# A change to a kernel

A Trainium2 kernel in raw Bass. Each change is traced through the code before it is run; then its result is given, and at the end why.

## The inputs

From the reference program:

~~~python
D_MODEL = 1024
BATCH = 1
SEQ = 256
DEPTH = 1
HEAD_DIM = 64
SB_HEADS = 4
DSA_HEADS = 4
NSA_HEADS = 4
BRANCH_WIDTH = 4 * HEAD_DIM
IDX_HEADS = 4
IDX_DIM = 64
DSA_TOPK = 256
CMP_LEN = 32
CMP_STRIDE = 16
CMP_HIDDEN = 128
SEL_LEN = 64
SEL_TOPN = 16
WINDOW = 512
N_MEM = 256
MEM_HEADS = 4
MEM_HEAD_DIM = 64
D_FF = ((8 * D_MODEL + 3 * 256 - 1) // (3 * 256)) * 256
Q_BLOCK = 128
ROPE_THETA = 10000.0
RMS_EPS = 1e-6
FORCED_SCORE = 1e4
IN_SPLITS = (
    ('q_a', SB_HEADS * HEAD_DIM), ('k_a', SB_HEADS * HEAD_DIM), ('v_a', SB_HEADS * HEAD_DIM),
    ('q_b', DSA_HEADS * HEAD_DIM), ('k_b', HEAD_DIM), ('v_b', HEAD_DIM),
    ('q_idx', IDX_HEADS * IDX_DIM), ('k_idx', IDX_DIM), ('w_idx', IDX_HEADS),
    ('q_c', NSA_HEADS * HEAD_DIM), ('k_cmp', HEAD_DIM), ('v_cmp', HEAD_DIM),
    ('k_sel', HEAD_DIM), ('v_sel', HEAD_DIM), ('k_win', HEAD_DIM), ('v_win', HEAD_DIM),
    ('g_c', NSA_HEADS * 3),
    ('g_merge', 3 * D_MODEL),
)
FOX_HEADS = 8
def setup_inputs(seed=0):
    out = dict(first_inputs(seed))
    for name, value in second_inputs(seed + 1).items():
        if name != "x":
            out[name + "_2"] = value
    return out
def setup_inputs(seed=0):
    import zlib
    import numpy as np
    out = dict(_drawn_inputs(seed))
    spreads = {}
    factors = {'cmp_pos_k': 8.0,
     'cmp_pos_v': 3.814,
     'norm_mem_q': 8.0,
     'norm_mem_kv': 6.516,
     'q_norm_gain_2': 8.0,
     'k_norm_gain_2': 8.0,
     'fox_out_gain_2': 8.0,
     'ret_out_gain_2': 8.0}
    for name, (base, spread) in spreads.items():
        noise = np.random.default_rng([zlib.crc32(name.encode()), seed]).standard_normal(out[name].shape)
        drawn = base * np.exp(spread * noise) if base else spread * noise
        out[name] = __import__('jax').numpy.asarray(drawn.astype(out[name].dtype))
    for name, factor in factors.items():
        out[name] = (out[name] * factor).astype(out[name].dtype)
    return out
~~~

## The kernel

This version passes the check below. Parts that the changes do not touch are left out, as marked.

~~~python
from contextlib import ExitStack
import numpy as np
import concourse.bass as bass
from concourse import mybir
F32 = mybir.dt.float32
F32R = mybir.dt.float32r
ALU = mybir.AluOpType
ACT = mybir.ActivationFunctionType
X = mybir.AxisListType.X
P = 128
T = 256
NT = T // P
D = 1024
KD = D // P
HD = 64
# ... lines 16 to 20 left out
TOPK = min(256, T // 4)
CMP_LEN, CMP_STRIDE, CMP_HIDDEN = 32, 16, 128
NC = (T - CMP_LEN) // CMP_STRIDE + 1
W_COLS = 256
# ... lines 25 to 30 stand in the diff
QA, KA, VA, QB, KB, VB, QI, KI, WI, QC, KCMP, VCMP, KSEL, VSEL, KWIN, VWIN, GC, GM = np.cumsum(
    [0, 256, 256, 256, 256, 64, 64, 256, 64, 4, 256, 64, 64, 64, 64, 64, 64, 12]).tolist()
PROJ = GM
TAIL = PROJ - 8 * 256
FQ, FK, FV, FOG, FF, RQ, RK, RV, RG = np.cumsum([0, 512, 512, 512, 512, 8, 512, 512, 512]).tolist()
# ... lines 36 to 41 left out
COL_AT = dict(norm_mix=0, norm_mem_kv=8, norm_mem_q=16, norm_ffn=24, b_ada=32, pos_k=80, pos_v=96,
# ... lines 43 to 71 left out
GAIN = {0: "norm_mix", 1: "norm_mem_kv", 2: "norm_mem_q", 3: "norm_ffn"}
def plan():
    blocks = [("proj", j) for j in range(9)] + [("gate", j) for j in range(12)]
# ... lines 75 to 84 left out
    where = {b: s for s, b in enumerate(blocks)}
    table, raw, split_to, round_to = [], [], [0], [0]
    def add(*step):
        table.append(step)
    def split(upto):
        rounds(upto)
        while split_to[0] <= min(upto, len(blocks) - 1):
            add("residue", split_to[0])
            split_to[0] += 1
    def rounds(upto):
# ... lines 95 to 98 left out
    def evac(s):
        if blocks[s][0] == "ffn_in":
            add("scale", s)
            hidden.append(s)
        add("evac", s)
    hidden = []
    def block(*b, evac_now=True, ahead=True, hidden_first=False, between=None):
        s = where[b]
        split(s)
        if between:
            add("block", s, 0)
            steps(between)
            add("block", s, 1)
        else:
            add("block", s)
        if hidden and hidden_first:
            add("hidden", hidden.pop(0))
        if ahead:
            split(s + 2)
        if hidden and not hidden_first:
            add("hidden", hidden.pop(0))
        if evac_now and b[0] not in ("up", "out", "mem_o", "ffn_out", "out2", "mlp_out"):
            evac(s)
    def steps(some):
        for step in some:
            if step[0] in ("split", "rounds"):
                (split if step[0] == "split" else rounds)(where[step[1:]])
            else:
                if step[0] == "cmp_product" and step[2] == 0:
                    raw.append(("cmp_w1", step[1]))
                add(*step)
                if step[0] == "pv" and step[1] in UNIT_ENDS:
                    add("o_group", UNIT_ENDS[step[1]])
# ... lines 132 to 142 left out
    def rstd(n):
        add("ssq_cols", n)
        add("rstd", n)
        if n != 2:
            add("diag", n)
# ... lines 148 to 162 left out
    def more_ada():
        for j in ada:
            raw.append(("ada", j))
            add("ada", j)
            return
    raw.append(("split", 0))
    raw.append(("split", 1))
# ... lines 170 to 175 left out
    split(2)
    for c in range(4):
        add("ssq", 0, c)
    block("proj", 0, evac_now=False, ahead=False)
    sum_squares(0)
    block("proj", 1, evac_now=False)
    block("proj", 2, evac_now=False)
    rstd(0)
    for s in range(3):
        evac(s)
    block("proj", 3)
    add("rstd_row", 0)
    add("turn_qk", 0)
    block("proj", 4)
    add("turn_qk", 1)
    block("proj", 5)
    add("stick", 0), add("stick", 1)
    add("rope1", 1)
    block("proj", 6)
    steps([("suffix", 0), ("rope1", 0)])
    block("proj", 7, between=[("suffix", 1)])
    steps([("pv_stick", 0), ("stick", 2)])
    block("proj", 8)
    steps([("pv_stick", 1), ("stick", 3)])
    block("gate", 0, ahead=False, between=[("turn_qk", 4), ("turn_tail",), ("rounds", "gate", 2)])
    steps([("suffix", 2), ("split", "gate", 2), ("turn_qk", 5), ("gates_c",), ("rope1", 2)])
    block("gate", 1, ahead=False, between=[("suffix", 3)])
# ... lines 203 to 226 stand in the diff
    split(where["out", 0])
    add("merge", 1, 2), add("merge", 1, 3)
    block("up", 1, ahead=False)
    rounds(where["out", 1])
    add("merge", 2, 0), add("merge_sum", 0), add("merge", 2, 1), add("merged_lo", 0)
    add("merge", 2, 2), add("merge", 2, 3), add("merge_sum", 1)
    split(where["out", 1])
# ... lines 234 to 244 left out
    block("out", 3, ahead=False, between=[("ssq_cols", 1), ("rstd", 1), ("diag", 1), ("split", "mem_q")])
    residual(0, 2)
    block("mem_k", ahead=False, evac_now=False)
    sum_squares(2)
    split(where["mem_v",])
    add("rstd_row", 1)
    evac(where["mem_k",])
    block("mem_q", ahead=False, between=[("ssq_cols", 2), ("rstd", 2), ("split", "mem_o")])
    rounds(where["ffn_in", 0])
    add("mem_v", 0)
    for u in range(12, 16):
        add("scores", u)
    add("mem_v", 1)
    add("mem_v", 2)
    split(where["ffn_in", 0])
    evac(where["mem_v",])
    for u in range(12, 16):
        add("turn_p", u)
    add("pv", 12), add("pv", 13)
    add("o_mem", 0)
    add("pv", 14), add("pv", 15)
    add("o_mem", 1)
    add("turn_mem", 0), add("turn_mem", 1)
    split(where["ffn_in", 1])
    block("mem_o", ahead=False)
    residual(1, 3)
    parts = {"first": table}
    table = parts["ffn"] = []
# ... lines 273 to 280 stand in the diff
    evac(where["ffn_in", 1])
    for i in range(1, 11):
        block("ffn_in", 2 * i)
        if i == 1:
# ... lines 285 to 289 left out
        block("ffn_in", 2 * i + 1)
# ... lines 291 to 301 left out
    shifted(5, where["proj2", 0])
    after = {0: [], 1: [("rope2", 0)], 2: [("diag", 4)], 3: [("rstd_row", 4), ("rope2", 1)],
# ... lines 304 to 309 left out
             11: [("ret_pv", 2), ("ret_pv", 3), ("scores", 16), ("scores", 17), ("o_group", 8)],
             12: [("turn_p", 16), ("turn_p", 17), ("scores", 18), ("scores", 19), ("mix", 0, 0)]}
    inside = {10: [("turn_fox", i) for i in range(4)], 11: [("turn_fox", i) for i in range(4, 8)]}
    for j in range(13):
        if j:
            block("proj2", j, between=inside.get(j))
# ... lines 316 to 319 left out
    block("proj2", 13, between=[("pv", 16), ("pv", 17)])
    steps([("turn_p", 18), ("turn_p", 19), ("scores", 20), ("scores", 21), ("mix_scale", 0, 0)])
    block("proj2", 14, between=[("pv", 18), ("pv", 19)])
    steps([("turn_p", 20), ("turn_p", 21), ("scores", 22), ("scores", 23), ("mix_scale", 0, 1), ("mix_tanh", 0),
           ("mix_gate", 0, 0), ("ada_bias", 12, 20), ("mod", 1)])
    block("proj2", 15, between=[("pv", 20), ("pv", 21), ("mix_gate", 0, 1), ("mix", 1, 0)])
    steps([("turn_p", 22), ("turn_p", 23), ("mix_scale", 1, 0)])
# ... lines 327 to 357 left out
UNITS = [("b", t, hp) for t in range(NT) for hp in range(2)] + [("c", t, h) for t in range(NT) for h in range(4)]
# ... lines 359 to 377 left out
FF_BLOCK = PROJ2_BLOCKS.index((FF, FH))
# ... lines 379 to 383 left out
def columns_of(w):
# ... lines 385 to 388 left out
    for name, at in COL_AT.items():
        rows = np.reshape(source[name], (-1, P))
        out[:, at:at + rows.shape[0]] = rows.transpose()
    return out
def weight_stream(w):
    _, blocks, _, raw_order = plan()
# ... lines 395 to 398 left out
    def ffn_in(j):
# ... lines 400 to 403 left out
    up = np.reshape(w["w_up"][0], (-1, D))
    of = dict(
        proj=lambda j: columns(w["w_in"][0], 256 * j, min(256, PROJ - 256 * j)),
        gate=lambda j: columns(w["w_in"][0], GM + 256 * j),
        mem_k=lambda j: columns(w["w_mem_kv"][0], 0), mem_v=lambda j: columns(w["w_mem_kv"][0], 256),
        mem_q=lambda j: columns(w["w_mem_q"][0], 0), mem_o=lambda j: whole_rows(w["w_mem_o"][0], 0),
        up=lambda j: whole_rows(up, j), out=lambda j: whole_rows(w["w_out"][0], j), ffn_in=ffn_in,
        ffn_out=lambda j: whole_rows(w["w_ffn_out"][0], j),
        proj2=lambda j: columns(w["w_in_2"][0], *PROJ2_BLOCKS[j]),
# ... lines 413 to 415 left out
    stream = np.zeros((len(raw_order), P, BLOCK), np.float32)
    for i, what in enumerate(raw_order):
        b = blocks[what[1]] if what[0] == "split" else what
# ... lines 419 to 421 left out
def two_blocks_kernel(nc, d, stream, consts_dram, out_dram):
    parts, blocks, where, raw_order = plan()
    table = [step for part in parts.values() for step in part]
    with ExitStack() as ctx:
        names = {}
        def sb(stack, name, shape, dt=F32):
            return stack.enter_context(nc.sbuf_tensor("sb_" + name, shape, dt))
        def sem(name):
            if name not in names:
# ... lines 431 to 438 stand in the diff
        ones = sb(ctx, "ones", [P, P])
        weigh = sb(ctx, "weigh", [P, KD, 2])
        mod = sb(ctx, "mod", [P, 48])
        neg_max = sb(ctx, "neg_max", [P, 24, 2])
        mem_scale = sb(ctx, "mem_scale", [P, NT])
        u_hi = sb(ctx, "u_hi", [P, KD, T], F32R)
        u_lo = sb(ctx, "u_lo", [P, KD, T], F32R)
        work = sb(ctx, "work", [P, NT * 2 * FH * AUG])
        rstd_bc = sb(ctx, "rstd_bc", [P, 3, T])
        masked = sb(ctx, "masked", [P, 2, 512])
        prob = sb(ctx, "prob", [P, 2, 512])
        prob_t = sb(ctx, "prob_t", [P, 2, 512])
        const = sb(ctx, "const", [P, DECAY_AT])
        scale1 = sb(ctx, "scale1", [P, 2, KD])
        c_row = sb(ctx, "c_row", [P, D])
        mean_square = sb(ctx, "mean_square", [P, 7, NT])
        summed = sb(ctx, "summed", [P, 2, T])
        rstd = sb(ctx, "rstd", [P, 7, NT])
        mhalf = sb(ctx, "mhalf", [P, NT * FH])
# ... lines 458 to 463 stand in the diff
        s = ExitStack()
        merged_hi, merged_lo = scope(s, ("merged_hi", [P, KD, T], F32R), ("merged_lo", [P, KD, T], F32R))
# ... lines 466 to 474 stand in the diff
                first, ("gates", [P, 24, T]), ("qk_t", [P, 14, T]), ("km_t", [P, 2, T]), ("vm", [P, 2, T]),
                ("sel_neg", [P, NT, T]), ("cmp_in", [P, 2, 256]), ("kc_bd", [P, 2, 16]),
                ("w2k", [P, 2, HD]), ("w2v", [P, HD]), ("hid_x", [P, 2, 16]), ("hid_t", [P, 2, 16]),
# ... lines 478 to 480 left out
        merged = qk_t[:, 4:12, :].rearrange("p (c m) t -> p c (m t)", c=4)
        first.close()
        ff = ExitStack()
# ... lines 484 to 490 stand in the diff
        mixed, = scope(s, ("mixed", [P, 2, 2, KD // 2, T], F32R))
        s.close()
        ret_t, fox_t, proj2, gains, logit, soft, fstat, decays = scope(
            second, ("ret_t", [P, 2 * RH, T]), ("fox_t", [P, 2 * FH, T]), ("proj2", [P, NT, PROJ2]),
# ... lines 495 to 497 left out
        banks = [ctx.enter_context(nc.psum_tensor(f"bank{b}", [P, 512], F32)) for b in range(8)]
        filled = [sem(f"bank{b}_filled") for b in range(8)]
        freed = [sem(f"bank{b}_freed") for b in range(8)]
        raw_loaded = [sem(f"raw{r}_loaded") for r in range(RAW)]
# ... lines 502 to 507 left out
        diag = prob[:, 0, 0:T].rearrange("p (t q) -> p t q", t=NT)
# ... lines 509 to 519 left out
        ret_rows = [proj2[:, t, RK:RK + 512] for t in range(NT)]
# ... lines 521 to 523 left out
        def width(s):
            b = blocks[s]
            if b[0] == "proj":
                return min(256, PROJ - 256 * b[1])
            return PROJ2_BLOCKS[b[1]][1] if b[0] == "proj2" else 256
        def shaped(flat, what, s=None):
            kind = what[0]
            if kind in ("up", "out", "ffn_out", "out2", "mlp_out", "mem_o"):
                return flat.rearrange("p (k n) -> p k n", k=2)
            if kind == "cmp_w1":
                return flat.rearrange("p (k n) -> p k n", k=16)
            if kind == "ada":
# ... lines 536 to 541 stand in the diff
            eng.wait_ge(raw_loaded[i % RAW], 16 * (i // RAW + (i % RAW > 1)))
            return raw[:, i % RAW, :]
        lease, uses, fills = {}, [0] * 8, [0] * 8
        turn_of = {"stream": 0, "score": 0, "turn": 0}
        POOL = {"stream": (0, 1), "score": (4, 5), "turn": (6, 7)}
        def wait_filled(eng, key):
            b, n, _ = lease[key]
# ... lines 549 to 552 left out
        def wait_evacuated(eng, key):
            b, _, n = lease[key]
            eng.wait_ge(freed[b], n)
        used_at = {}
        def wait_used(eng, s):
            at = used_at[s]
            if at[0] == "block_used":
                eng.wait_ge(sem("block_used"), at[1])
            else:
                wait_filled(eng, at[0])
# ... lines 563 to 566 left out
        def gain_col(n, k):
            if n < 5:
                at = COL_AT[GAIN[n]] + k
                return cols[:, at:at + 1]
            return scale1[:, n - 5, k:k + 1]
        def u_of(n):
            if n == 6:
                return wide_hi[:, :, 0:T], wide_lo[:, :, 0:T]
            return (mem_t_hi, mem_t_lo) if n == 1 else (u_hi, u_lo)
# ... lines 576 to 581 left out
        def source_of(n):
            return mem_t if n == 1 else h
        block = ctx.enter_context(nc.Block())
        @block.tensor
        def _(pe):
# ... lines 587 to 596 left out
            def stay_warm(ps, n):
                for _ in range(n):
# ... lines 599 to 615 left out
                    nc.tensor.matmul(out, a_hi, b_lo, start=False, stop=False, skip_group_check=True)
                    last = nc.tensor.matmul(out, a_lo, b_hi, start=False, stop=(k == KD - 1), skip_group_check=True)
                return last
            def weights(s):
# ... lines 620 to 626 stand in the diff
                ps = banks[lease[key][0]] if cut else claim(key, bank)
                w_hi, w_lo = weights(s)
                if ready is not None:
                    for k in half(KD, cut):
# ... lines 631 to 635 left out
                for t in half(NT, cut):
# ... lines 637 to 640 left out
            def by_feature(s, key, bank, x_hi, x_lo, ready=None, cut=None):
                ps = banks[lease[key][0]] if cut else claim(key, bank)
                w_hi, w_lo = weights(s)
                if ready is not None:
                    for k in half(KD, cut):
                        ready(k)
                        last = step([ps[:, m * T:m * T + T] for m in range(2)], k, (
                            [(w_hi[:, k, m * P:m * P + P], w_lo[:, k, m * P:m * P + P]) for m in range(2)],
                            [(x_hi[:, k, :], x_lo[:, k, :])] * 2))
                    return last
                for m in half(2, cut):
                    f = slice(m * P, m * P + P)
                    last = product(ps[:, m * T:m * T + T], [
                        (w_hi[:, k, f], w_lo[:, k, f], x_hi[:, k, :], x_lo[:, k, :]) for k in range(KD)])
                return last
            def accumulate(s, cut, group, x_hi, x_lo, k0, first, last_one):
# ... lines 657 to 659 left out
                for c in half(4, cut):
# ... lines 661 to 675 left out
            def take(s, cut=None):
                kind, j = blocks[s][0], blocks[s][-1]
                key = ("block", s)
                if kind == "proj2" and PROJ2_BLOCKS[j][0] == FF:
                    ps = claim(key, "stream")
                    w_hi, w_lo = weights(s)
                    last = product(ps[0:FH, 0:T], [
                        (w_hi[:, k, :], w_lo[:, k, :], u_hi[:, k, :], u_lo[:, k, :]) for k in range(KD)])
                elif kind == "proj" and j == 8:
                    ps = claim(key, "stream")
                    w_hi, w_lo = weights(s)
                    last = product(ps[0:TAIL, 0:T], [
                        (w_hi[:, k, :], w_lo[:, k, :], u_hi[:, k, :], u_lo[:, k, :]) for k in range(KD)])
                elif kind in ("proj", "proj2"):
                    n = 0 if kind == "proj" else 5
                    bank = j if kind == "proj" and j < 4 else j + 1 if kind == "proj2" and j < 3 else "stream"
                    ready = half_of_first if s == 1 else split_of(n) if j == (kind == "proj2") else None
                    last = by_token(s, key, bank, u_hi, u_lo, width(s), ready, cut)
# ... lines 694 to 704 stand in the diff
                    return up(s, j, cut)
                else:
                    if kind == "out":
                        if j == 0:
# ... lines 709 to 711 left out
                    elif kind == "out2":
                        wait_evacuated(pe, ("turn_mixed", j))
                        part = mixed[:, int(j < 2)]
                        args = (part[:, 0], part[:, 1], 2 * (j % 2), j == 2, j == 1)
                    elif kind == "mem_o":
# ... lines 717 to 719 left out
                        args = (mem_t_hi, mem_t_lo, 0, True, True)
# ... lines 721 to 724 left out
                    last, key = accumulate(s, cut, kind, *args)
                    if not args[4] and cut != 0:
# ... lines 727 to 729 left out
                if cut == 0:
# ... lines 731 to 734 left out
            def mlp_in(s, j, cut):
# ... lines 736 to 757 left out
            def mem_v(i):
# ... lines 759 to 772 left out
            def up(s, j, cut):
                w_hi, w_lo = weights(s)
                x_hi, x_lo = (turned_hi, turned_lo) if j == 0 else (u_hi[:, 2 * j:, :], u_lo[:, 2 * j:, :])
                for c in half(4, cut):
                    ps = claim(("up", j, c), c)
                    if c == 0:
                        wait_evacuated(pe, ("turn_o", j))
# ... lines 780 to 787 left out
            def split_of(n):
                def ready(k):
                    if n == 0 and k % 2 == 0:
                        pe.wait_ge(sem("first_lo"), k // 2 + 1)
                    pe.wait_ge(sem(f"u{n}_lo"), k + 1)
                return ready
# ... lines 794 to 799 left out
            def raw_product(n, k):
# ... lines 801 to 807 left out
                pe.wait_ge(sem(f"raw{n}_lo"), k + 1)
# ... lines 809 to 818 left out
                last.then_inc(sem(f"raw{n}_used"), 1)
            def ssq_cols(n, c=None):
# ... lines 821 to 837 left out
            def rstd_row(n):
                ps = claim(("rstd_row", n), "turn")
                pe.wait_ge(sem(f"diag{n}"), 1)
                fill(nc.tensor.matmul(ps[:, 0:T], ones[:, :], diag.rearrange("p t q -> p (t q)"),
                                      start=True, stop=True), ("rstd_row", n))
            def turn_qk(i):
                ps = claim(("turn_qk", i), "turn")
                kind = TURNS[i][0]
                if kind in ("QA", "KA"):
                    wait_evacuated(pe, ("block", where["proj", 0 if kind == "QA" else 1]))
                else:
                    pe.wait_ge(sem("rope_done"), {"QC": 3, "KSW": 4, "QI": 1, "KIB": 2, "QB": 2}[kind])
                at = {"QA": QA, "KA": KA, "QC": QC, "QI": QI, "QB": QB}
# ... lines 851 to 860 left out
            def turn_tail():
                ps = claim(("turn_tail",), "turn")
                wait_evacuated(pe, ("block", where["proj", 8]))
# ... lines 864 to 867 left out
            def stick(hd):
                ps = claim(("stick", hd), "score")
                if hd == 0:
                    wait_evacuated(pe, ("turn_qk", 0))
                    wait_evacuated(pe, ("turn_qk", 1))
# ... lines 873 to 884 left out
            def pv_stick(hd):
                pe.wait_ge(sem("exp_done"), hd + 1)
                if hd == 0:
                    claim(("o", 0), O_BANK[0])
                    wait_evacuated(pe, ("block", where["proj", 2]))
# ... lines 890 to 896 left out
            def index(t):
                n = P * (t + 1)
                for i in range(2):
                    ps = claim(("index", t, i), "score")
                    if t == 0 and i == 0:
                        wait_evacuated(pe, ("turn_qk", 4))
                        wait_evacuated(pe, ("turn_qk", 5))
# ... lines 904 to 908 left out
            def turn_cmp(i):
# ... lines 910 to 912 left out
                else:
                    wait_evacuated(pe, ("block", where["proj", 7]))
# ... lines 915 to 918 left out
            def cmp_product(i, part):
# ... lines 920 to 936 left out
            def cmp_scores():
                wait_evacuated(pe, ("cmp_kv",))
                wait_evacuated(pe, ("turn_qk", 2))
                ps = claim(("cmp_scores",), "score")
                both = kc_bd[:, :, :].rearrange("p a n -> p (a n)")
                for t in range(NT):
                    for m in range(2):
                        at = 16 * (4 * t + 2 * m)
# ... lines 945 to 947 left out
            def turn_cmp_p():
# ... lines 949 to 953 left out
            def cmp_pv():
                wait_evacuated(pe, ("turn_cmp_p",))
# ... lines 956 to 960 left out
            def scores(u):
# ... lines 962 to 964 left out
                if u == 4:
                    wait_evacuated(pe, ("turn_qk", 3))
                if u == 0:
                    wait_evacuated(pe, ("turn_qk", 6))
# ... lines 969 to 991 left out
            def turn_p(u):
                kind, t, _ = UNITS[u]
# ... lines 994 to 999 left out
            def pv(u):
# ... lines 1001 to 1005 left out
                if u == 12:
                    wait_evacuated(pe, ("block", where["mem_v",]))
                if u == 16:
                    wait_evacuated(pe, ("block", where["proj2", PROJ2_LAST[FV]]))
                wait_evacuated(pe, ("turn_p", u))
                for m in range(2):
                    at = HD * {"b": 4 * t + 2 * i + m, "c": 2 * i + m, "mem": 4 * t + 2 * i + m, "fox": 2 * i + m}[kind]
# ... lines 1013 to 1022 left out
            def turn_o(c):
# ... lines 1024 to 1039 left out
            def forget():
                ps = claim(("forget",), "turn")
                wait_evacuated(pe, ("block", where["proj2", FF_BLOCK]))
# ... lines 1043 to 1071 left out
            def ret_scores(hd):
# ... lines 1073 to 1075 left out
                ps = claim(("ret_scores", hd), "score")
# ... lines 1077 to 1080 left out
            def ret_pv(hd):
                wait_evacuated(pe, ("ret_scores", hd))
                if hd == 0:
                    claim(("o", 8), O_BANK[8])
                    claim(("o", 9), O_BANK[9])
                    wait_evacuated(pe, ("block", where["proj2", PROJ2_LAST[RV]]))
                w, c = prob[:, hd % 2, :], RV + RD * hd
                o0, o1 = (banks[O_BANK[8 + t]][:, RD * hd:RD * hd + RD] for t in range(NT))
                nc.tensor.matmul(o0, w[:, 0:P], proj2[:, 0, c:c + RD], start=True, stop=True)
                nc.tensor.matmul(o1, w[:, P:T], proj2[:, 0, c:c + RD], start=True, stop=False)
                nc.tensor.matmul(o1, w[:, T:T + P], proj2[:, 1, c:c + RD], start=False, stop=True) \
# ... lines 1092 to 1101 left out
            run(dict(block=take, mem_v=mem_v, raw=raw_product, ssq_cols=ssq_cols, rstd_row=rstd_row, turn_qk=turn_qk, turn_tail=turn_tail, stick=stick, suffix=suffix,
                     pv_stick=pv_stick, index=index, turn_cmp=turn_cmp, cmp_product=cmp_product, cmp_kv=cmp_kv,
                     cmp_scores=cmp_scores, turn_cmp_p=turn_cmp_p, cmp_pv=cmp_pv, scores=scores, turn_p=turn_p,
                     pv=pv, turn_o=turn_o, turn_mem=turn_mem, forget=forget, forget_sum=forget_sum,
# ... lines 1106 to 1108 left out
        def _(act):
            chain = [0]
            def link(ins):
                chain[0] += 1
                ins.then_inc(sem("act_chain"), 1)
                act.wait_ge(sem("act_chain"), chain[0])
# ... lines 1115 to 1131 stand in the diff
                    last = nc.scalar.activation(dst[:, t, :], both[:, t, :], ACT.Copy, scale=rstd[:, n, t:t + 1])
                free(last, key)
            def evac(s):
                kind, j = blocks[s][0], blocks[s][-1]
                key = ("block", s)
                n = width(s)
                if kind == "gate":
                    wait_evacuated(act, key)
                    g = gates[:, 2 * j:2 * j + 2, :]
                    nc.scalar.activation(g, g, ACT.Tanh, scale=0.5).then_inc(sem("gate_ready"), 1)
                    return
                if kind in ("mem_k", "mem_v"):
                    return
                if kind == "mlp_in":
                    if j >= 2:
                        act.wait_ge(sem("hidden_ready"), 22 + j - 1)
                    for m in range(2):
                        wait_evacuated(act, ("mlp", j, m))
                        x = slice(m * T, m * T + T)
                        nc.scalar.activation(act_out[:, j % 2, x], before_relu[:, j % 2, x], ACT.Relu,
                                             bias=bias[:, 2 * (j % 2) + m:2 * (j % 2) + m + 1]) \
                            .then_inc(sem("relu_done"), 1)
                    return
                if kind == "ffn_in":
                    wait_evacuated(act, key)
                    if j >= 2:
                        act.wait_ge(sem("hidden_ready"), j - 1)
                    nc.scalar.activation(act_out[:, j % 2, 0:T], masked[:, j % 2, 0:T], ACT.Silu) \
                        .then_inc(sem("silu_ready"), 1)
                    return
                ps = wait_filled(act, key)
                both = ps[:, 0:2 * n].rearrange("p (t n) -> p t n", t=2)
                if kind == "proj" and j == 8:
                    free(nc.scalar.copy(tail_t[:, :], ps[0:TAIL, 0:T]), key)
                elif kind == "proj":
                    by_rstd(proj[:, :, 256 * j:256 * j + n], both, 0, key)
                elif kind == "mem_q":
                    free(nc.scalar.copy(qm_t, both), key)
                elif kind == "proj2" and PROJ2_BLOCKS[j][0] == FF:
                    free(nc.scalar.copy(logit_t[:, :], ps[0:FH, 0:T]), key)
                else:
                    c = PROJ2_BLOCKS[j][0]
                    free(nc.scalar.copy(proj2[:, :, c:c + n], both), key)
# ... lines 1175 to 1182 left out
            def u_split(n, c):
# ... lines 1184 to 1191 left out
                for k in (2 * c, 2 * c + 1):
                    nc.scalar.activation(u_of(n)[0][:, k, :], source_of(n)[:, k, :], ACT.Copy, scale=gain_col(n, k)) \
                        .then_inc(sem(f"u{n}_hi" if n < 5 else f"raw{n}_hi"), 1)
# ... lines 1195 to 1205 left out
            def u_norm(n, k):
                act.wait_ge(sem(f"u{n}_scaled"), k + 1)
                at = 24 * (n - 5) + k
# ... lines 1209 to 1220 left out
            def turn_qk(i):
                ps = wait_filled(act, ("turn_qk", i))
# ... lines 1223 to 1250 left out
            def cmp_hidden(i):
# ... lines 1252 to 1267 left out
            def turn_cmp_p():
                ps = wait_filled(act, ("turn_cmp_p",))
                free(nc.scalar.copy(cmp_in[:, 1, :], ps[:, 0:T]), ("turn_cmp_p",))
            def scores(u):
                kind, t, _ = UNITS[u]
# ... lines 1273 to 1277 left out
                if kind == "mem":
                    src, by = wait_filled(act, ("scores", u)), mem_scale[:, t:t + 1]
# ... lines 1280 to 1284 left out
            def turn_p(u):
                kind, t, _ = UNITS[u]
                n, q = 2 * P * (NT if kind == "mem" else t + 1), EXP_ORDER[u]
                ps = wait_filled(act, ("turn_p", u))
# ... lines 1289 to 1293 left out
            def turn_to(dst, key):
                ps = wait_filled(act, key)
                nc.scalar.copy(dst, ps[:, :].rearrange("p (m n) -> p m n", m=2)).then_inc(sem("turn_hi"), 1)
            def turn_o(c):
# ... lines 1298 to 1322 left out
            def mix_tanh(part):
                src, dst = ((RG, RQ), (FOG, FOG))[part]
                wait_evacuated(act, ("block", where["proj2", PROJ2_LAST[src]]))
# ... lines 1326 to 1335 left out
        def _(pool):
# ... lines 1337 to 1343 left out
            def rstd_of(n):
                for m in ((5, 4) if n == 5 else (n,)):
                    wait_evacuated(pool, ("ssq_cols", n))
                    nc.gpsimd.tensor_tensor(rstd[:, m, :], mean_square[:, m, :], mhalf[:, 0:NT], ALU.pow) \
                        .then_inc(sem("rstd_ready"), 1)
            def merge(i, c):
                if i == 1:
                    dst = merged[:, c, :]
                    wait_evacuated(pool, ("up", UP_ORDER[1], c))
# ... lines 1353 to 1359 left out
            run(dict(rstd=rstd_of, merge=merge, fox_square=head_stat, mix=lambda part, t: head_stat(2 + part + t)))
        @block.vector
        def _(dve):
# ... lines 1363 to 1368 left out
            def f32(ap):
                return ap.bitcast(F32)
            def over(ap, n):
                shape = list(ap.shape) + [n]
                return ap.unsqueeze(len(shape) - 1).broadcast_to(shape)
# ... lines 1374 to 1390 stand in the diff
                if kind == "gate":
                    ps = wait_filled(dve, ("block", s))
                    r = rstd_bc[:, ROW_SLOT[0], :].unsqueeze(1).broadcast_to([P, 2, T])
                    if j == 0:
                        wait_evacuated(dve, ("rstd_row", 0))
                    free(tt(gates[:, 2 * j:2 * j + 2, :], ps[:, :].rearrange("p (m n) -> p m n", m=2), r, ALU.mult),
                         ("block", s))
                    return
                if kind == "mem_k":
                    ps = wait_filled(dve, ("block", s))
                    wait_evacuated(dve, ("rstd_row", 1))
                    r = rstd_bc[:, ROW_SLOT[1], :].unsqueeze(1).broadcast_to([P, 2, T])
                    free(tt(km_t[:, :, :], ps[:, :].rearrange("p (m n) -> p m n", m=2), r, ALU.mult), ("block", s))
                    return
                if kind == "mem_v":
                    ps = wait_filled(dve, ("block", s))
                    for t in range(NT):
                        last = ts(vm[:, t, :], ps[:, t * T:t * T + T], rstd[:, 1, t:t + 1], None, ALU.mult)
                    free(last, ("block", s))
                    return
                if kind != "mlp_in":
                    return
                if j == 0:
                    wait_evacuated(dve, ("rstd_row", 6))
                if j >= 2:
                    dve.wait_ge(sem("relu_done"), 2 * j - 2)
                for m in range(2):
                    ps = wait_filled(dve, ("mlp", j, m))
                    nc.vector.tensor_copy(bias[:, 2 * (j % 2) + m:2 * (j % 2) + m + 1], ps[:, T:T + 1])
                    free(tt(before_relu[:, j % 2, m * T:m * T + T], ps[:, 0:T], rstd_bc[:, ROW_SLOT[6], :], ALU.mult),
                         ("mlp", j, m))
            def hidden(s):
                kind, j = blocks[s][0], blocks[s][-1]
                dve.wait_ge(sem("hidden_ready"), j if kind == "ffn_in" else 22 + j)
                if kind == "ffn_in":
# ... lines 1426 to 1441 left out
                tt(dst_lo, x, f32(dst_hi), ALU.subtract).then_inc(sem("hidden_ready"), 1)
# ... lines 1443 to 1452 left out
            def u_split(n, c):
                if n == 0:
                    dve.wait_ge(sem(f"x{c // 2}_loaded"), 16)
                part = f"u{n}" if n < 5 else f"raw{n}"
                for k in (2 * c, 2 * c + 1):
                    dve.wait_ge(sem(part + "_hi"), k + 1)
                    up, dst = u_of(n)
                    stt(dst[:, k, :], source_of(n)[:, k, :], gain_col(n, k), f32(up[:, k, :]), ALU.mult,
                        ALU.subtract).then_inc(sem(part + "_lo"), 1)
            def shift(i):
                if i:
                    dve.wait_ge(sem("shift_hi"), KD + 1)
                    tt(wide_lo[:, :, T:T + 2], mod[:, 24:32].unsqueeze(2).broadcast_to([P, KD, 2]),
                       f32(wide_hi[:, :, T:T + 2]), ALU.subtract).then_inc(sem("shift_lo"), 1)
                for k in range(0 if i else KD):
                    dve.wait_ge(sem("shift_hi"), k + 1)
                    stt(shift_lo[:, k, :], ones[:, :], mod[:, k:k + 1], f32(shift_hi[:, k, :]), ALU.mult,
                        ALU.subtract).then_inc(sem("shift_lo"), 1)
# ... lines 1471 to 1497 left out
            def diag_of(n):
# ... lines 1499 to 1502 left out
                tt(diag, ident.unsqueeze(1).broadcast_to([P, NT, P]), r, ALU.mult).then_inc(sem(f"diag{n}"), 1)
            def u_norm(n, k):
# ... lines 1505 to 1511 left out
                at = 24 * (n - 5) + k
                stt(u_lo[:, k, :], scaled[:, k % 4, :], mod[:, at:at + 1], f32(u_hi[:, k, :]), ALU.add,
                    ALU.subtract).then_inc(sem(f"u{n}_lo"), 1)
            def u_scale(n, k):
                if k >= 4:
                    dve.wait_ge(sem(f"u{n}_lo"), k - 3)
                if k < KD - 1:
                    dve.wait_ge(sem(f"raw{n}_used"), k + 1)
# ... lines 1520 to 1532 left out
            def turn_o(c):
                up = (turned_hi[:, :, :], u_hi[:, 2:4, :], u_hi[:, 4:6, :])[c]
# ... lines 1535 to 1541 left out
            def turn_mixed(c):
                part, two = mixed[:, int(c < 2)], slice(2 * (c % 2), 2 * (c % 2) + 2)
# ... lines 1544 to 1555 left out
            def rope1(g):
                c0, heads, last_block = ((QB, 5, 4), (QI, 5, 5), (QC, 5, 7), (KSEL, 2, 8))[g]
                wait_evacuated(dve, ("turn_tail",) if last_block == 8 else ("block", where["proj", last_block]))
# ... lines 1559 to 1594 left out
            def index(t):
                n = P * (t + 1)
                if t == 0:
                    link(ts(idx_w[:, :, :], proj[:, :, WI:WI + 4], 1.0 / 16, None, ALU.mult))
                score, x = sel_neg[:, t, 0:n], spare[:, 0:n]
                mask = cst("causal")[:, 2 * P - n:2 * P] if t == 0 else cst("causal")
                for i in range(2):
                    ps = wait_filled(dve, ("index", t, i))
                    for m in range(2):
                        hd = i + 2 * m
                        ins = ts(x, ps[:, m * n:m * n + n], 0.0, idx_w[:, t, hd:hd + 1], ALU.max, ALU.mult)
                        if m:
                            free(ins, ("index", t, i))
                            wait_evacuated(dve, ("index", t, i))
                        else:
                            link(ins)
                        link(tt(score, x, mask if hd == 0 else score, ALU.add))
# ... lines 1612 to 1621 stand in the diff
            def turn_cmp(i):
                key = ("turn_cmp", i)
                ps = wait_filled(dve, key)
                x = cmp_in[:, i, :].rearrange("p (k n) -> p k n", k=16)
# ... lines 1626 to 1633 left out
            def cmp_hidden(i):
                key = ("cmp_hidden", i)
# ... lines 1636 to 1643 left out
            def cmp_hid():
# ... lines 1645 to 1652 left out
            def cmp_scores():
# ... lines 1654 to 1663 left out
                tt(s, s, over(cmp_m[:, :], NC), ALU.subtract).then_inc(sem("cmp_shifted"), 1)
# ... lines 1665 to 1668 left out
            def turn_cmp_p():
# ... lines 1670 to 1682 left out
            def scores(u):
                kind, t, _ = UNITS[u]
# ... lines 1685 to 1723 left out
            def o_group(g):
# ... lines 1725 to 1782 left out
            def merge_sum(c):
                wait_evacuated(dve, ("up", UP_ORDER[2], c))
# ... lines 1785 to 1793 left out
            def residual(i, c):
# ... lines 1795 to 1803 left out
                for m in range(2):
                    k = 2 * c + m
                    gate = mod[:, 24 * (i - 3) + 16 + k:24 * (i - 3) + 17 + k]
                    last = stt(h[:, k, :], x[:, m, :], gate, h[:, k, :], ALU.mult, ALU.add)
                free(last, key)
            def final_norm():
                wait_evacuated(dve, ("rstd_row", 4))
                for k in range(KD):
                    at = COL_AT["norm_final"] + k
# ... lines 1813 to 1843 left out
            def fox_square(s):
                c = (FQ, FK)[s]
                wait_evacuated(dve, ("block", where["proj2", PROJ2_LAST[c]]))
# ... lines 1847 to 1884 left out
            def rope2(s):
                wait_evacuated(dve, ("block", where["proj2", PROJ2_LAST[(RQ, RK)[s]]]))
# ... lines 1887 to 1922 left out
            def mix_gate(part, t):
                dve.wait_ge(sem("mix_tanh"), 1 + part)
# ... lines 1925 to 1944 left out
        def _(sp):
# ... lines 1946 to 1956 left out
            for i, what in enumerate(raw_order):
                if i >= RAW:
                    before = raw_order[i - RAW]
                    if before == ("split", 0):
                        sp.wait_ge(sem("first_lo"), 4)
                    elif before[0] == "split":
# ... lines 1963 to 1965 left out
                    else:
                        wait_filled(sp, ("cmp_hidden", before[1]))
                b = blocks[what[1]] if what[0] == "split" else what
                n = KD * width(what[1]) if what[0] == "split" else BLOCK
                if i >= 2:
                    load(raw[:, i % RAW, 0:n], stream[i, :, 0:n], raw_loaded[i % RAW])
# ... lines 1972 to 1977 left out
                if b == ("out", 2):
                    sp.wait_ge(sem("branch_merged"), 4)
                    load(mem_t[:, :, :], d["mem"], "mem_loaded")
# ... lines 1981 to 1984 left out
                if b == ("ffn_in", 7):
# ... lines 1986 to 1993 left out
                two = slice(2 * c, 2 * c + 2)
                wait_evacuated(sp, ("mlp_out", c))
                load(out_dram[:, two, :], h[:, two, :], "stored")
            sp.wait_ge(sem("stored"), 16 * 4)
# ... lines 1998 to 2004 stand in the diff
        arrays[f"in_{name}"] = a
        d[name] = nc.dram_tensor(f"in_{name}", a.shape, mybir.dt.from_np(a.dtype), kind="ExternalInput").ap()
    x = np.concatenate([columns_of(inputs), feature_major(inputs["x"]).reshape(P, -1)], 1)
    for name, a in (("x", x), ("mem", feature_major(inputs["mem"]))):
# ... lines 2009 to 2018 left out
~~~

## The check

Each version is built for the chip and then run in the instruction-level simulator with its race detector on. The run must end, and the outputs must be finite and agree with the reference within bounds. A version can fail by a data race, a semaphore race, a deadlock, NaN or inf, wrong values, a read of memory that it has not written, or a refusal by the build. The simulator fills memory that was never written with NaN and refuses most reads of bytes that still belong to an earlier tile.

## Change 1, to the kernel above

~~~diff
--- before.py
+++ after.py
@@ -25,6 +25,7 @@
 ROWS = 256
 BLOCK = KD * W_COLS
 RAW, SPLIT = 4, 3
+PLACE = BLOCK + 128
 D_FF = 2816
 FH, RH, RD = 8, 4, 128
 AUG = HD + 2
@@ -203,24 +204,32 @@
     steps([("pv_stick", 2), ("split", "gate", 3), ("turn_cmp", 0)])
     block("gate", 2, between=[("pv_stick", 3), ("o_group", 0), ("turn_cmp", 1), ("index", 0), ("rope1", 3)])
     steps([("cmp_product", 0, 0)])
-    block("gate", 3, between=[("cmp_product", 0, 1), ("cmp_hidden", 0)])
-    steps([("cmp_product", 1, 0), ("topk", 0, 0), ("turn_qk", 2)])
-    block("gate", 4, between=[("cmp_product", 1, 1), ("cmp_hidden", 1), ("cmp_hid",)])
-    steps([("index", 1), ("turn_qk", 3)])
+    block("gate", 3, between=[("cmp_product", 0, 1), ("cmp_hidden", 0), ("topk", 0, 0)])
+    steps([("cmp_product", 1, 0), ("topk", 0, 1), ("turn_qk", 2)])
+    block("gate", 4, between=[("cmp_product", 1, 1), ("cmp_hidden", 1), ("cmp_hid",), ("topk", 0, 2)])
+    steps([("index", 1), ("turn_qk", 3), ("topk", 0, 3)])
     block("gate", 5, between=[("cmp_kv",)])
-    steps([("scores", 4), ("scores", 5), ("turn_o", 0)])
+    steps([("scores", 4), ("scores", 5), ("topk", 1, 0), ("turn_o", 0)])
     block("gate", 6, ahead=False, between=[("cmp_scores",), ("rounds", "gate", 8)])
     steps([("turn_p", 4), ("turn_p", 5), ("scores", 6), ("scores", 7)])
-    block("gate", 7, ahead=False, between=[("pv", 4), ("pv", 5), ("turn_cmp_p",), ("split", "gate", 8), ("turn_qk", 6)])
-    steps([("turn_p", 6), ("turn_p", 7), ("scores", 8), ("scores", 9), ("split", "gate", 9), ("topk", 0, 1)])
-    block("gate", 8, between=[("cmp_pv",), ("o_group", 1)])
-    steps([("pv", 6), ("pv", 7), ("turn_p", 8), ("turn_p", 9), ("scores", 10), ("scores", 11), ("topk", 1, 0)])
-    block("gate", 9, between=[("pv", 8), ("pv", 9)])
-    steps([("turn_p", 10), ("turn_p", 11), ("scores", 0), ("scores", 1), ("topk", 1, 1)])
-    block("gate", 10, between=[("pv", 10), ("pv", 11)])
-    steps([("turn_p", 0), ("turn_p", 1), ("scores", 2), ("scores", 3)])
-    block("gate", 11, between=[("pv", 0), ("pv", 1)])
-    steps([("turn_p", 2), ("turn_p", 3)])
+    block("gate", 7, ahead=False, between=[("pv", 4), ("pv", 5), ("turn_cmp_p",), ("split", "gate", 8), ("topk", 1, 1), ("turn_qk", 6)])
+    steps([("turn_p", 6), ("turn_p", 7), ("scores", 8), ("scores", 9), ("topk", 1, 2), ("split", "gate", 9)])
+    block("gate", 8, ahead=False, evac_now=False, between=[("cmp_pv",), ("o_group", 1)])
+    steps([("rounds", "gate", 10), ("pv", 6), ("pv", 7), ("turn_p", 8), ("turn_p", 9), ("scores", 10), ("scores", 11)])
+    evac(where["gate", 8])
+    steps([("split", "gate", 10), ("topk", 1, 3)])
+    block("gate", 9, ahead=False, evac_now=False, between=[("pv", 8), ("pv", 9)])
+    steps([("rounds", "gate", 11), ("turn_p", 10), ("turn_p", 11), ("scores", 0), ("scores", 1)])
+    evac(where["gate", 9])
+    split(where["gate", 11])
+    block("gate", 10, ahead=False, evac_now=False, between=[("pv", 10), ("pv", 11)])
+    steps([("rounds", "up", 0), ("turn_p", 0), ("turn_p", 1), ("scores", 2), ("scores", 3)])
+    evac(where["gate", 10])
+    split(where["up", 0])
+    block("gate", 11, ahead=False, evac_now=False, between=[("pv", 0), ("pv", 1)])
+    steps([("rounds", "up", 2), ("turn_p", 2), ("turn_p", 3)])
+    evac(where["gate", 11])
+    split(where["up", 2])
     block("up", 0, ahead=False, between=[("merge", 0, 0), ("merge", 0, 1), ("pv", 2), ("pv", 3), ("turn_o", 2),
                                          ("merge", 0, 2), ("split", "up", 1), ("merge", 0, 3)])
     block("up", 2, ahead=False, between=[("merge", 1, 0), ("merge", 1, 1), ("turn_o", 1)])
@@ -273,8 +282,7 @@
     block("ffn_in", 0, evac_now=False, ahead=False)
     sum_squares(3)
     split(where["ffn_in", 2])
-    rstd(3)
-    block("ffn_in", 1, evac_now=False, ahead=False)
+    block("ffn_in", 1, evac_now=False, ahead=False, between=[("ssq_cols", 3), ("rstd", 3), ("diag", 3)])
     split(where["ffn_in", 3])
     add("rstd_row", 3)
     evac(where["ffn_in", 0])
@@ -431,8 +439,8 @@
                 names[name] = ctx.enter_context(nc.semaphore(name))
             return names[name]
         raw = sb(ctx, "raw", [P, RAW, BLOCK])
-        hi = sb(ctx, "hi", [P, SPLIT, BLOCK], F32R)
-        lo = sb(ctx, "lo", [P, SPLIT, BLOCK], F32R)
+        hi = sb(ctx, "hi", [P, SPLIT * PLACE], F32R)
+        lo = sb(ctx, "lo", [P, SPLIT * PLACE], F32R)
         hx = sb(ctx, "h", [P, NCOLS + KD * T])
         cols = hx[:, 0:NCOLS]
         h = hx[:, NCOLS:].rearrange("p (k t) -> p k t", k=KD)
@@ -458,6 +466,8 @@
         den = sb(ctx, "den", [P, 24, 2])
         rden = sb(ctx, "rden", [P, 24, 2])
         sb(ctx, "gap", [P, P // 4])
+        turned_hi = sb(ctx, "turned_hi", [P, 2, T], F32R)
+        turned_lo = sb(ctx, "turned_lo", [P, 2, T], F32R)
         def scope(stack, *specs):
             return [sb(stack, *s) for s in specs]
         first = ExitStack()
@@ -466,9 +476,8 @@
         s.close()
         proj, = scope(first, ("proj", [P, NT, PROJ]))
         s = ExitStack()
-        mem_t, mem_t_hi, mem_t_lo, turned_hi, turned_lo = scope(s, ("mem_t", [P, KD, T]), ("mem_t_hi", [P, KD, T], F32R),
-                                          ("mem_t_lo", [P, KD, T], F32R), ("turned_hi", [P, 2, T], F32R),
-                                          ("turned_lo", [P, 2, T], F32R))
+        _, mem_t_hi, mem_t_lo, mem_t = scope(s, ("gap_mem", [P, 3 * P // 4]), ("mem_t_hi", [P, KD, T], F32R),
+                                             ("mem_t_lo", [P, KD, T], F32R), ("mem_t", [P, KD, T]))
         s.close()
         gates, qk_t, km_t, vm, sel_neg, cmp_in, kc_bd, w2k, w2v, hid_x, hid_t, hid_k, hid_v, cmp_s, cmp_m, \
             cmp_d, gate_c, idx_w, best = scope(
@@ -484,7 +493,7 @@
         hid_hi, hid_lo, hid, act_out, shift_hi, shift_lo, wide_hi, wide_lo = scope(
             ff, ("hid_hi", [P, 4, T], F32R), ("hid_lo", [P, 4, T], F32R), ("hid", [P, 512]), ("act_out", [P, 2, 512]),
             ("shift_hi", [P, KD, P], F32R), ("shift_lo", [P, KD, P], F32R),
-            ("wide_hi", [P, KD, T + 32], F32R), ("wide_lo", [P, KD, T + 32], F32R))
+            ("wide_hi", [P, KD, T + 128], F32R), ("wide_lo", [P, KD, T + 128], F32R))
         ff.close()
         second = ExitStack()
         s = ExitStack()
@@ -536,6 +545,11 @@
                 return flat.rearrange("p (m k) -> p m k", m=2)
             n = width(s) if s is not None else 256
             return flat[:, 0:KD * n].rearrange("p (k n) -> p k n", k=KD)
+        def place(tile, s):
+            kind, j = blocks[s][0], blocks[s][-1]
+            streamed = kind == "mem_v" or kind == "proj" and j < 8 or kind == "proj2" and j != FF_BLOCK
+            at = s % SPLIT * PLACE + (96 if streamed else 0)
+            return tile[:, at:at + BLOCK]
         raw_at = {what: i for i, what in enumerate(raw_order)}
         def raw_ready(eng, what):
             i = raw_at[what]
@@ -620,7 +634,7 @@
                 if s >= 2:
                     pe.wait_ge(sem("lo_ready"), s)
                 w = blocks[s]
-                return shaped(hi[:, s % SPLIT, :], w, s), shaped(lo[:, s % SPLIT, :], w, s)
+                return shaped(place(hi, s), w, s), shaped(place(lo, s), w, s)
             def half(n, cut):
                 return range(n) if cut is None else range(n // 2 * cut, n // 2 * (cut + 1))
             def by_token(s, key, bank, x_hi, x_lo, n, ready=None, cut=None):
@@ -694,11 +708,11 @@
                 elif kind == "gate":
                     last = by_feature(s, key, "stream", u_hi, u_lo, None, cut)
                 elif kind == "mem_k":
-                    last = by_feature(s, key, 0, mem_t_hi, mem_t_lo, split_of(1))
+                    last = by_feature(s, key, "score", mem_t_hi, mem_t_lo, split_of(1))
                 elif kind == "mem_q":
                     last = by_feature(s, key, 1, u_hi, u_lo, split_of(2), cut)
                 elif kind == "ffn_in":
-                    last = by_feature(s, key, j if j < 2 else "score", u_hi, u_lo, split_of(3) if j == 0 else None)
+                    last = by_feature(s, key, j if j < 2 else "score", u_hi, u_lo, split_of(3) if j == 0 else None, cut)
                 elif kind == "mlp_in":
                     return mlp_in(s, j, cut)
                 elif kind == "up":
@@ -1115,17 +1129,17 @@
             def first_round(c):
                 n = slice(512 * c, 512 * c + 512)
                 act.wait_ge(sem(f"first{c}_loaded"), 16)
-                nc.scalar.copy(hi[:, 0, n], raw[:, 0, n]).then_inc(sem("first_hi"), 1)
+                nc.scalar.copy(place(hi, 0)[:, n], raw[:, 0, n]).then_inc(sem("first_hi"), 1)
             def round_half(i):
                 n = slice(BLOCK // 2 * i, BLOCK // 2 * (i + 1))
                 act.wait_ge(sem(f"half{i}_loaded"), 16)
-                nc.scalar.copy(hi[:, 1, n], raw[:, 1, n]).then_inc(sem("hi_ready" if i else "half_hi"), 1)
+                nc.scalar.copy(place(hi, 1)[:, n], raw[:, 1, n]).then_inc(sem("hi_ready" if i else "half_hi"), 1)
             def round_block(s):
                 x = raw_ready(act, ("split", s))
                 n = KD * width(s) if width(s) != 256 else BLOCK
                 if s >= SPLIT:
                     wait_used(act, s - SPLIT)
-                nc.scalar.copy(hi[:, s % SPLIT, 0:n], x[:, 0:n]).then_inc(sem("hi_ready"), 1)
+                nc.scalar.copy(place(hi, s)[:, 0:n], x[:, 0:n]).then_inc(sem("hi_ready"), 1)
             def by_rstd(dst, both, n, key):
                 act.wait_ge(sem("rstd_ready"), RSTD_ORDER[n] + 1)
                 for t in range(NT):
@@ -1374,17 +1388,17 @@
             def first_residue(c):
                 n = slice(512 * c, 512 * c + 512)
                 dve.wait_ge(sem("first_hi"), c + 1)
-                tt(lo[:, 0, n], raw[:, 0, n], f32(hi[:, 0, n]), ALU.subtract).then_inc(sem("first_lo"), 1)
+                tt(place(lo, 0)[:, n], raw[:, 0, n], f32(place(hi, 0)[:, n]), ALU.subtract).then_inc(sem("first_lo"), 1)
             def half_residue(i):
                 n = slice(BLOCK // 2 * i, BLOCK // 2 * (i + 1))
                 dve.wait_ge(sem("hi_ready" if i else "half_hi"), 1)
-                tt(lo[:, 1, n], raw[:, 1, n], f32(hi[:, 1, n]), ALU.subtract) \
+                tt(place(lo, 1)[:, n], raw[:, 1, n], f32(place(hi, 1)[:, n]), ALU.subtract) \
                     .then_inc(sem("lo_ready" if i else "half_lo"), 1)
             def residue(s):
                 x = raw[:, raw_at["split", s] % RAW, :]
                 n = KD * width(s) if width(s) != 256 else BLOCK
                 dve.wait_ge(sem("hi_ready"), s)
-                tt(lo[:, s % SPLIT, 0:n], x[:, 0:n], f32(hi[:, s % SPLIT, 0:n]), ALU.subtract) \
+                tt(place(lo, s)[:, 0:n], x[:, 0:n], f32(place(hi, s)[:, 0:n]), ALU.subtract) \
                     .then_inc(sem("lo_ready"), 1)
             def evac(s):
                 kind, j = blocks[s][0], blocks[s][-1]
@@ -1612,10 +1626,10 @@
             def topk(t, part):
                 n = P * (t + 1)
                 score = sel_neg[:, t, 0:n]
-                for _ in range(TOPK // 16):
+                for _ in range(TOPK // 32):
                     link(nc.vector.max(best[:, :], score))
                     link(nc.vector.match_replace(score, best[:, :], score, TAKEN))
-                if part:
+                if part == 3:
                     mask = cst("causal")[:, 2 * P - n:2 * P] if t == 0 else cst("causal")
                     link(ts(score, score, 2 * NEG, NEG, ALU.is_gt, ALU.mult))
                     link(tt(score, score, mask, ALU.add))
@@ -1998,7 +2012,8 @@
 def kernel(**inputs):
     import concourse.bacc as bacc
     from concourse.bass_utils import run_bass_kernel_spmd
-    nc = bacc.Bacc("TRN2", target_bir_lowering=False, num_devices=1)
+    nc = bacc.Bacc("TRN2", target_bir_lowering=False, num_devices=1,
+                   dynamic_dma_scratch_size=8192)
     arrays, d = {}, {}
     for name in SMALL:
         a = np.ascontiguousarray(inputs[name])
~~~

### Trace

1. Hunks in order.
 - `PLACE = BLOCK + 128` = 2176.
 - Plan: `topk` in four parts. Gates 8 to 11 take `ahead=False, evac_now=False`, with `rounds`, `evac` and `split` placed by hand.
 - `ffn_in 1` is cut, with `ssq_cols`, `rstd`, `diag` of 3 inside.
 - `hi`, `lo` become flat `[P, 6528]`.
 - `turned_hi`, `turned_lo` become persistent.
 - The memory scope is reordered: a 96-float gap, `mem_t_hi`, `mem_t_lo`, `mem_t`.
 - `wide_hi`, `wide_lo` rows grow from T+32 to T+128.
 - `place` is added, and its users are PE weights, ACT rounds and DVE residues.
 - `mem_k` moves from bank 0 to the score pool (4, 5). `ffn_in` passes `cut`.
 - `topk` runs `TOPK // 32` rounds and finishes at `part == 3`.
 - DMA scratch is 8192.

2. Top-k count. TOPK = min(256, 64) = 64. Formerly 4 rounds of 8 ran in each of 2 parts, which is 64. Now 2 rounds of 8 run in each of 4 parts, again 64. The plan has (0,0), (0,1), (0,2), (0,3), then (1,0) to (1,3), each once. `index 0` stands in gate 2, before (0,0). `index 1` stands before (1,0). Is the mask final before `scores 0`? (0,3) precedes gate 5 and (1,3) precedes gate 9, while `scores 0` follows gate 9. The two sets of calls touch `sel_neg[:, t]` for different t. `best` is shared, but every max and match_replace is inside `link`. `index(1)` now falls between (0,2) and (0,3), and writes `sel_neg[:, 1]` and `spare`, not `best`. Closed.

3. `place`. Slot 2 streamed: 4352 + 96 + 2048 = 6496, below 6528. Slot 0 streamed ends at 2144, below 2176, so neighbours do not meet. Block 0 is `proj 0`: `first_round` and `first_residue` use `place(·, 0)`, and `weights(0)` uses the same +96. `proj 8` has +0 in all three. For `("mem_k",)`, j is a string, but `kind == "proj" and j < 8` stops before the comparison. The flat slice is `[P, BLOCK]`, which `shaped` slices as before. Writer and reader compute one address.

4. Rounds around gates 8 to 11. s is 17 to 20 (9 proj blocks first), up 0 is 21. Round 19 waits for use of 16 (gate 7, before it). Round 20 waits for 17 and stands after block 17. Round 21 waits for 18 and stands after block 18. The `up 2` round, 22 if it is next, waits for 19 and stands after block 19. Residue 19 precedes block 19, residue 20 stands after evac 9 and before block 20, and residue 21 before up 0. Raw loads wait on residues four entries back, for example 22 on 18, already issued. No wait points forward in the plan.

5. Stream banks. Gate 8 now stays unevacuated through pv 6, 7, turn_p 8, 9 and scores 10, 11. Can gate 10, which takes its bank again from pool (0, 1), block the evacuation? PE issues gate 8, those steps, gate 9, then gate 10. DVE reaches `evac(gate 8)` after work whose PE producers precede gate 9. Gate 9 takes the other bank. So gate 8 is freed without gate 10. Gate 10 and 11 are evacuated before `up 0` claims banks 0 and 1. The order of `gate_ready` increments is still 0 to 11. No cycle.

6. Cut `ffn_in 1`. `by_feature` with cut 0 claims bank 1 and does m = 0. With cut 1 it reuses `lease[key]` and does m = 1. `ready` is None for j = 1, so the loop over `half(2, cut)` is the one taken. Each group finishes before the next start, on disjoint columns, so clearing the bits of the bank harms no open sum; the Trainium skill's page on PSUM says bits are cleared, not data. `rstd_row 3` still follows `diag 3`. The bank that `ssq_cols` uses is in left-out lines; `mem_q` is also cut in bank 1, with `ssq_cols 2` inside.

7. `mem_k` in the score pool. `claim` takes a pool name as for the others. DVE frees it in `evac(mem_k)`, which precedes `scores 12` in the plan. A held `mem_v` bank does not alter. Its evacuation reads `ps` through `wait_filled`, so the bank number follows. The parity of later score banks changes, but the printed consumers look their bank up in the lease.

8. Space. `hi` and `lo` grow 2 × 1536 = 3072 B and turned adds 2 × 2048 = 4096 B: 7168 B persistent. The scratch releases 16384 − 8192 = 8192 B. The ff scope is 4096 + 4096 + 2048 + 4096 + 4096 + 4096 + 12288 + 12288 = 47104 B. The second scope holds at least 16384 + 16384 + 32832 = 65600 B, so ff does not set the peak. The memory scope ends at 17024 + 384 + 24576 = 41984 B, inside `first`. The peak grows by less than was released, provided the builder hands that scratch to tensors.

9. Memory aliases. `proj` is 17024 B, and `gates` starts there. Relative to gates, `mem_t_hi` is 384 to 8576, `mem_t_lo` 8576 to 16768, `mem_t` 16768 to 24960. So `mem_t` covers gate rows 16.4 to 23 and the first 384 B of `qk_t` slot 0. Formerly it covered rows 0 to 7, the first branch merged. Does the DMA, gated by `sp.wait_ge(sem("branch_merged"), 4)`, now overwrite gates of branch 2 before they are read? Up order in the plan is 0, 2, 1, so branch 2 is the second merge. On Pool, `if i == 1:` has `dst = merged[:, c, :]` and waits for `("up", UP_ORDER[1], c)`. A sum exists only from the second branch on, so four such merges would cover branches 0 and 2. The lines that increment `branch_merged` are left out, so this stays a real risk: counting branch 0 alone would make it a race.

10. `qk_t` slot 0. Old `turned_hi` began at 24576, on slot 0, and was written by `turn_o 0` long before this load, so slot 0's earlier contents were already dead there. `up 0` now reads persistent `turned`, away from the load. `mem_t_hi` and `mem_t_lo` take rows 0 to 16.4, written by ACT and DVE after the merges in the plan; the old copies likewise covered rows of the last-merged branch.

11. ff aliases. `shift_hi` at 14336 to 18432 now meets `mem_t_hi` from 17408, last read by `mem_o`. The exact position of `shift` is left out; its inputs belong to the second block. `wide_lo` reaches further into `proj2` (to offset 14336), over RQ and RK and most of RV. The wide body is written for norm 6, after `out2`. The column step `shift(1)` is placed in left-out lines.

12. Weighing. Counts, slots, banks and semaphores close, and the space growth is covered. The riskiest new access is the `mem_t` load over branch 2's gates; `sp.wait_ge(sem("branch_merged"), 4)` together with Pool's `if i == 1` most likely closes it. The likeliest alternative is a data race there. The forecast is a pass.

Verdict before the run: it passes the check (chance of passing: 77 in 100).

### Result

The version passed the check. It also gave the right result on a Trainium2 chip.

## Why change 1 passed

A near version deadlocked:

~~~text
DeadlockException: Deadlock detected!
simulate(): machine quiescent with 20 timeline(s) still parked — deadlock:
  core 0 I-2254: parked on SemWait { wait: SyncWait { sync_type: semaphore, id: 109, ant_name: Some("bank1_freed"), wait_mode: sem_ge_imm, wait_value: Some(18), wait_reg: None }, receive_overhead_ns: 12 }
  core 0 I-7298: parked on SemWait { wait: SyncWait { sync_type: semaphore, id: 106, ant_name: Some("bank6_filled"), wait_mode: sem_ge_imm, wait_value: Some(23), wait_reg: None }, receive_overhead_ns: 8 }
[cut]
~~~

From that version to this one:

~~~diff
--- before.py
+++ after.py
@@ -713,5 +713,5 @@
                     last = by_feature(s, key, 1, u_hi, u_lo, split_of(2), cut)
                 elif kind == "ffn_in":
-                    last = by_feature(s, key, j if j < 2 else "score", u_hi, u_lo, split_of(3) if j == 0 else None)
+                    last = by_feature(s, key, j if j < 2 else "score", u_hi, u_lo, split_of(3) if j == 0 else None, cut)
                 elif kind == "mlp_in":
                     return mlp_in(s, j, cut)
~~~

The easiest place to break is `ffn_in 1`. The plan line `block("ffn_in", 1, evac_now=False, ahead=False, between=[...])` makes `block` emit `("block", s, 0)`, then `ssq_cols`, `rstd` and `diag` of 3, then `("block", s, 1)`. PE therefore enters `by_feature` twice for one bank.

The added `cut` argument keeps this right. `banks[lease[key][0]] if cut else claim(key, bank)` claims bank 1 only for cut 0, and `half(2, cut)` does m = 0, then m = 1. Both halves are complete sums in disjoint columns.

The near version differs only in dropping `cut`. With `None`, both visits claim bank 1 and compute both halves. The second claim must wait for a release of the first fill, but the evacuation of `ffn_in 1` stands later in the plan, after `add("rstd_row", 3)`. The message shows a wait on `bank1_freed` for 18, likely that claim. The wait on `bank6_filled` for 23 is likely a consumer of a turn-pool product, such as `rstd_row 3`, which PE never reaches. The message names neither operation. The deciding rule, that a claim waits for the bank's previous user to free it, comes from the message and the code's lease scheme.

The trace in hindsight. Step 6 decided it, reading the cut path and the single claim of bank 1.

Step 8 is false at "16384 + 16384 + 32832 = 65600 B". With RH = 4, `ret_t` is 2·4·256·4 = 8192 B, so the sum is 57408 B (taking `PROJ2` as 4104), still above 47104. Step 11 is false at "to offset 14336" and "most of RV": `proj2` starts at 24576, so `wide_lo` covers its offsets 10240 to 22528: the last 8 columns of RQ and all of RK, RV and RG in token row 0 (16416 B), and the first 6112 B of row 1.

Steps 4 (raw order), 6 (bank of `ssq_cols`), 9 (`branch_merged`) and 11 (`shift`) rested on left-out lines. The pass settles the doubts of 9 and 11 for the simulator's check; the chip run shows only a right result.

To carry over. When a plan change splits a block into two visits with work between, check that its handler passes the cut argument on, so that the second visit reuses the leased bank and does not claim it before its evacuation.
